# A change to a kernel

A Trainium2 kernel in Tile. Each change is traced through the code before it is run; then its result is given, and at the end why.

## The inputs

From the reference program:

~~~python
D_MODEL = 2048
BATCH = 1
SEQ = 256
DEPTH = 1
D_MIX = D_MODEL
D_SSD = D_MIX // 2
SSD_HEAD_DIM = 64
SSD_HEADS = D_SSD // SSD_HEAD_DIM
SSD_GROUPS = 2
SSD_HEADS_PER_GROUP = SSD_HEADS // SSD_GROUPS
SSD_STATE = 128
SSD_CONV = 5
SSD_CHUNK = 128
SSD_CONV_DIM = D_SSD + 2 * SSD_GROUPS * SSD_STATE
D_POOL = D_MIX - D_SSD
POOL_WINDOWS = (2, 4, 8, 16)
POOL_GROUPS = len(POOL_WINDOWS)
POOL_GROUP_DIM = D_POOL // POOL_GROUPS
D_IN_PROJ = D_SSD + SSD_CONV_DIM + 2 * SSD_HEADS + D_POOL
D_FF = 5632
FFN_CONV = 3
D_PLE = 256
EPS = 1e-6
F32 = jnp.float32
DEPTH_2 = 2
N_MIXERS = 2
N_FOX_LAYERS = (DEPTH_2 + 1) // 2
N_RET_LAYERS = DEPTH_2 // 2
FOX_HEAD_DIM = 128
FOX_HEADS = D_MODEL // FOX_HEAD_DIM
FOX_WIDTH = FOX_HEADS * FOX_HEAD_DIM
FOX_BLOCK = 128
FOX_IN_COLS = 4 * FOX_WIDTH + FOX_HEADS
RET_QK_DIM = 256
RET_HEADS = D_MODEL // RET_QK_DIM
RET_V_DIM = 2 * RET_QK_DIM
RET_QK_WIDTH = RET_HEADS * RET_QK_DIM
RET_V_WIDTH = RET_HEADS * RET_V_DIM
RET_CHUNK = 128
def setup_inputs(seed=0):
    out = dict(first_inputs(seed))
    for name, value in second_inputs(seed + 1).items():
        if name != "x":
            out[name + "_2"] = value
    return out
def setup_inputs(seed=0):
    import zlib
    import numpy as np
    out = dict(_drawn_inputs(seed))
    spreads = {}
    factors = {'mix_norm_pre': 2.675,
     'mix_norm_post': 3.727,
     'ssd_conv_b': 3.243,
     'ssd_norm': 5.015,
     'ffn_norm_pre': 3.505,
     'ffn_norm_post': 4.981,
     'ffn_conv_b': 5.13,
     'ple_norm_pre': 8.0,
     'ple_norm_post': 5.334,
     'fox_q_gain_2': 8.0,
     'fox_k_gain_2': 8.0,
     'ssd_d': 4.978}
    for name, (base, spread) in spreads.items():
        noise = np.random.default_rng([zlib.crc32(name.encode()), seed]).standard_normal(out[name].shape)
        drawn = base * np.exp(spread * noise) if base else spread * noise
        out[name] = __import__('jax').numpy.asarray(drawn.astype(out[name].dtype))
    for name, factor in factors.items():
        out[name] = (out[name] * factor).astype(out[name].dtype)
    return out
~~~

## The kernel

This version passes the check below. Parts that the changes do not touch are left out, as marked.

~~~python
import math
from collections import deque
from contextlib import ExitStack
import numpy as np
import concourse.bass as bass
import concourse.tile as tile
from concourse import mybir
from concourse._compat import with_exitstack
F32 = mybir.dt.float32
F32R = mybir.dt.float32r
BF16 = mybir.dt.bfloat16
AF = mybir.ActivationFunctionType
ALU = mybir.AluOpType
AX = mybir.AxisListType
P = 128
S = 256
D = 2048
NSLOT = 25
# ... lines 19 to 24 stand in the diff
def constants():
    i = np.arange(P)
    c1 = np.zeros((P, 1664), np.float32)
    c1[:, 0:128] = i[:, None] <= i[None, :]
    c1[:, 128:256] = i[:, None] >= i[None, :]
    c1[:, 256:384] = i[:, None] > i[None, :]
# ... lines 31 to 33 left out
    for g, k in enumerate((2, 4, 8, 16)):
# ... lines 35 to 52 left out
class Stream:
    def __init__(self, k, order):
        self.k, self.order = k, order
        self.raw, self.pair = {}, {}
        self.nload = self.nsplit = self.ndone = 0
# ... lines 58 to 60 left out
        self.live += [LIVE[-1][1]] * (len(order) + 16 - len(self.live))
    def _load(self):
        i = self.nload
        key, parts, kt, n = self.order[i]
        r = self.k.slot([P, kt, n], F32, "raw")
        for dst, src in parts:
            self.k.nc.sync.dma_start(dst(r), src)
        self.raw[i] = r
        self.nload += 1
    def _split(self):
        i = self.nsplit
        if i not in self.raw:
            self._load()
        key, parts, kt, n = self.order[i]
        r = self.raw.pop(i)
        if kt == 16:
            w = self.k.slot([P, kt, 64], F32R, "few")
            if n < 32:
                self.k.nc.vector.tensor_scalar(w[:, :, n : 32], r, 0.0, None, op0=ALU.mult)
            self.k.nc.scalar.activation(w[:, :, :n], r, AF.Copy)
            self.k.nc.vector.tensor_sub(w[:, :, 32 : 32 + n], r, w[:, :, :n].bitcast(F32))
            self.pair[i] = (w, None)
            self.nsplit += 1
            return
        hi = self.k.slot([P, kt, n], F32R, "hi")
        lo = self.k.slot([P, kt, n], F32R, "lo")
        self.k.nc.scalar.activation(hi, r, AF.Copy)
        self.k.nc.vector.tensor_sub(lo, r, hi.bitcast(F32))
        self.pair[i] = (hi, lo)
        self.nsplit += 1
    def fits(self, pairs, raws):
        d = self.ndone
        for t in range(d, d + max(pairs, 1) + 1):
# ... lines 94 to 99 stand in the diff
            pairs, raws = self.nsplit - self.ndone, self.nload - self.nsplit
            if self.nload < n and raws < 3 and self.fits(pairs, raws + 1):
                self._load()
            elif most and self.nsplit < n and raws and pairs < MAXPAIR and self.fits(pairs + 1, raws):
                self._split()
                most -= 1
            elif self.nload < n and raws < 4 and self.fits(pairs, raws + 1):
                self._load()
            else:
                return
    def get(self, key, ahead=0, most=2):
        i = self.ndone + ahead
        assert self.order[i][0] == key, (self.order[i][0], key)
        while self.nsplit <= i:
            self._split()
        self.pump(most)
        return self.pair[i]
    def done(self):
        del self.pair[self.ndone]
        self.ndone += 1
class Kern:
# ... lines 121 to 124 left out
        self.psp = ctx.enter_context(tc.tile_pool(name="ps", bufs=8, space=bass.MemoryType.PSUM))
# ... lines 126 to 129 left out
    def nm(self, s):
        self.n += 1
        return f"{s}_{self.n}"
    def slot(self, shape, dt, name):
        return self.pool.tile(shape, dt, name=self.nm(name), tag="slot", bufs=NSLOT)
    def temp(self, shape, name="t", dt=F32):
        return self.pool.tile(shape, dt, name=self.nm(name), tag="temp", bufs=NTEMP)
    def tiny(self, shape, name="q"):
        return self.pool.tile(shape, F32, name=self.nm(name), tag="tiny", bufs=NTINY)
    def keep(self, shape, name, dt=F32):
        return self.pool.tile(shape, dt, name=name, tag=name)
    def ps(self, shape, name="ps"):
        return self.psp.tile(shape, F32, name=self.nm(name), tag="ps")
# ... lines 143 to 170 left out
    def fillers(self, fs, pieces):
        self.fill.extend(fs)
        self.left = pieces
    def defer(self, ticks, f):
        self.later.append([ticks, f])
    def tick(self):
        now = [f for n, f in self.later if n <= 1]
        self.later = [[n - 1, f] for n, f in self.later if n > 1]
        for f in now:
            f()
        if self.fill:
            n = -(-len(self.fill) // max(self.left, 1))
            for _ in range(n):
                self.fill.popleft()()
            self.left -= 1
    def drain(self):
        while self.fill:
            self.fill.popleft()()
    def part_a(self, ps, toks, hi, lo, xs, n, first, last, mid=None):
        kt = len(xs)
        for t in toks:
            for q in range(kt):
                if mid and q == kt // 2:
                    mid()
                xh, xl = xs[q][0][:, t * P : (t + 1) * P], xs[q][1][:, t * P : (t + 1) * P]
                o = ps[t][:, :n]
                self.mm(o, xh, hi[:, q, :n], first and q == 0, False)
                self.mm(o, xh, lo[:, q, :n], False, False)
                self.mm(o, xl, hi[:, q, :n], False, last and q == kt - 1)
    def unit_a(self, keys, x, evac, n=512, phased=0, between=None, mid=None):
        W = self.W
        ps = [self.ps([P, 512], "pa") for _ in range(2)]
        m = len(keys)
        np_ = m - phased
        for i in range(np_):
            hi, lo = W.get(keys[i], most=0 if between and not phased and i == 0 else 2)
            self.part_a(ps, (0,), hi, lo, x(i), n, i == 0, i == m - 1)
            if between and not phased and i == 0:
                between()
            self.part_a(ps, (1,), hi, lo, x(i), n, i == 0, i == m - 1)
            W.done()
            if i < m - 1:
                self.tick()
        if phased:
            for j in range(phased):
                i = np_ + j
                hi, lo = W.get(keys[i], ahead=j)
                self.part_a(ps, (0,), hi, lo, x(i), n, i == 0, i == m - 1)
            evac(0, ps[0])
            if between:
                between()
            for j in range(phased):
                i = np_ + j
                hi, lo = W.pair[W.ndone]
                self.part_a(ps, (1,), hi, lo, x(i), n, i == 0, i == m - 1, mid if j == phased - 1 else None)
                W.done()
                if j < phased - 1:
                    W.pump()
            evac(1, ps[1])
            W.pump()
# ... lines 231 to 238 stand in the diff
        ps = [self.ps([P, 2, S], "pb") for _ in range((nt + 1) // 2)]
        m = len(keys)
        for i in range(m):
            hi, lo = W.get(keys[i])
            xs = x(i)
            for q in range(len(xs)):
                xh, xl = xs[q]
                for j in range(nt):
# ... lines 247 to 249 left out
                    e = i == m - 1 and q == len(xs) - 1
                    self.mm(o, hi[:, q, c], xh, f and j % 2 == 0, False)
                    self.mm(o, hi[:, q, c], xl, False, False)
                    self.mm(o, lo[:, q, c], xh, False, e)
            W.done()
# ... lines 255 to 264 stand in the diff
        w, _ = W.get(key)
        for q in range(16):
            xh, xl = x(q // 4)[q % 4]
            self.mm(p[: 32 + m, :S], w[:, q, : 32 + m], xh, q == 0, False)
            self.mm(p[: 32 + m, :S], w[:, q, : 32 + m], xl, False, q == 15)
        W.done()
        W.pump()
        t = self.temp([P, S], "rows")
        self.act(t[: 32 + m], p[: 32 + m, :S], AF.Copy)
        return t
    def new_t(self, name):
# ... lines 276 to 283 stand in the diff
            if xt[i] is None:
                xt[i] = self.slot([P, 2, 4, S], F32R, "xt")
            o = xt[i][:, :, :, t * P : (t + 1) * P]
            self.act(o[:, 0], p, AF.Copy)
            self.nc.vector.tensor_sub(o[:, 1], p, o[:, 0].bitcast(F32))
    def row(self, ap):
        r = self.slot([P, D], F32, "row")
        self.nc.sync.dma_start(r, ap.to_broadcast([P, D]))
        return r
    def evac_rms(self, y, ssq, g, u, t, p):
        c = slice(u * 512, (u + 1) * 512)
        j = self.temp([P, 512], "junk")
        self.act(j, p, AF.Square, accum_out=ssq[:, t, u : u + 1])
        self.nc.vector.tensor_mul(y[t][:, c], p, g[:, c])
    def rms_add(self, h, y, ssq, t):
        r = self.tiny([P, 1], "r")
        self.nc.vector.tensor_reduce(r, ssq[:, t], axis=AX.X, op=ALU.add)
        self.rstd(r, r, 1.0 / D, self.eps6)
        s2 = self.tiny([P, 2], "s2")
# ... lines 303 to 307 left out
    def rms_apply(self, y, h, s2, g, t):
        r = self.tiny([P, 1], "r")
        self.nc.vector.tensor_reduce(r, s2, axis=AX.X, op=ALU.add)
        self.rstd(r, r, 1.0 / D, self.eps6)
# ... lines 312 to 318 left out
    def ln_apply(self, h, bn, g, b, t, done=None):
        mv = self.tiny([P, 2], "mv")
        self.nc.vector.bn_aggr(mv, bn[:, t])
        r = self.tiny([P, 1], "r")
        self.rstd(r, mv[:, 1:2], 1.0, self.eps5)
        for q in range(2):
# ... lines 325 to 327 left out
            if done:
                done(t, c)
    def dump(self, aps):
        o = 0
        flat = self.out.rearrange("a t d -> (a t d)").rearrange("(p f) -> p f", p=P)
        for x in aps:
            n = int(np.prod(x.shape[1:]))
            self.nc.sync.dma_start(flat[: x.shape[0], o : o + n], x.bitcast(F32))
            o += n
    def plan(self):
        a = self.a
        order = []
        def mat(name, w, r0, c0, n=512):
            src = w[r0 : r0 + 512, c0 : c0 + n].rearrange("(k p) n -> p k n", p=P)
            order.append(((name, r0, c0), [(lambda r: r, src)], 4, n))
        def full(name, w, c0, rows=range(0, 2048, 512)):
            for r0 in rows:
                mat(name, w, r0, c0)
        w = a["w_in"][0]
        full("w_in", w, 2592)
        full("w_in", w, 2048)
        full("w_in", w, 1024)
        full("w_in", w, 1536)
        order.append(("dt", [(lambda r: r, w[:, 2560:2592].rearrange("(k p) n -> p k n", p=P))], 16, 32))
        full("w_in", w, 3104)
        full("w_in", w, 0)
# ... lines 354 to 365 stand in the diff
            full("up", w, DFF + 512 * u)
            full("up", w, 512 * u)
        w = a["w_ffn_down"][0]
        for u in range(4):
            full("down", w, 512 * u, range(0, DFF, 512))
        for u in range(4):
            src = a["w_ple"][0][:, 512 * u : 512 * u + 512].rearrange("(k p) n -> p k n", p=P)
            order.append((("ple", u), [(lambda r: r, src)], 2, 512))
            full("gate", a["w_ple_gate"][0], 512 * u)
        w = a["fox_w_in_2"][0]
        full("fox", w, 4096)
        order.append(("f", [(lambda r: r, w[:, 8192:8208].rearrange("(k p) n -> p k n", p=P))], 16, 16))
        for g in range(4):
            if g:
                full("fox", w, 4096 + 512 * g)
            full("fox", w, 512 * g)
            full("fox", w, 2048 + 512 * g)
        for g in range(4):
            full("fox", w, 6144 + 512 * g)
        for u in range(4):
            full("fox_out", a["fox_w_out_2"][0], 512 * u)
        w = a["ret_w_in_2"][0]
        def qk(h):
            for r0 in range(0, 2048, 512):
                order.append(
                    (
                        ("qk", r0, h),
                        [
                            (lambda r: r[:, :, 0:256], w[r0 : r0 + 512, 256 * h : 256 * h + 256].rearrange("(k p) n -> p k n", p=P)),
                            (lambda r: r[:, :, 256:512], w[r0 : r0 + 512, 2048 + 256 * h : 2304 + 256 * h].rearrange("(k p) n -> p k n", p=P)),
# ... lines 396 to 410 left out
    def keys(self, name, c0, rows=range(0, 2048, 512)):
        return [(name, r0, c0) for r0 in rows]
# ... lines 413 to 424 left out
    def vectors(self):
# ... lines 426 to 448 left out
        def place():
            self.act(self.sel, base[:, 256:272], AF.Copy)
            self.act(r[3][0:8].rearrange("i (e q) -> i e q", e=2), dd[0:8].unsqueeze(2).to_broadcast([8, 2, 64]), AF.Copy)
            p = self.ps([P, 512], "cols")
            self.tr(p[:, 0:88], r[0][:88])
            self.tr(p[:, 88:96], r[3][:8])
            self.tr(p[:, 96:184], r[1][:88])
            self.tr(p[:, 184:274], r[2][:90])
            self.act(col, p[:, :274], AF.Copy)
        self.place = place
# ... lines 459 to 466 left out
    def run(self):
        nc, a = self.nc, self.a
        self.W = Stream(self, self.plan())
        h = [self.slot([P, D], F32, "h") for _ in range(2)]
        gr = self.slot([P, D], F32, "g1")
# ... lines 472 to 480 left out
        self.W.pump(0)
        self.vectors()
        gp = [self.ps([P, 512], "g") for _ in range(4)]
        for q in range(4):
            self.mm(gp[q], one[0:1], gr[0:1, 512 * q : 512 * q + 512], True, True)
        xt = self.new_t("xt")
        y = [self.slot([P, D], F32, "y") for _ in range(2)]
        def chain(t):
            s2 = self.tiny([P, 2], "s2")
            for q in range(2):
                c = slice(q * 1024, (q + 1) * 1024)
                self.act(y[t][:, c], h[t][:, c], AF.Square, accum_out=s2[:, q : q + 1])
            r = self.tiny([P, 1], "r")
            nc.vector.tensor_reduce(r, s2, axis=AX.X, op=ALU.add)
            self.rstd(r, r, 1.0 / D, self.eps6)
            for q in range(4):
# ... lines 497 to 504 stand in the diff
        if self.ffn():
            return
        if self.ple():
            return
        if self.fox():
            return
        self.ret()
    def conv5(self, dst, p, i0):
        for j in range(2):
            i = i0 + j
            o, s = dst[:, j], p[:, j]
            self.act(o, s, AF.Identity, scale=self.cw(2, i), bias=self.cb(i))
            for k in (0, 1, 3, 4):
                d = k - 2
                lo, hi = max(0, -d), S - max(0, d)
                self.stt(o[:, lo:hi], s[:, lo + d : hi + d], self.cw(k, i), o[:, lo:hi], ALU.mult, ALU.add)
        self.act(dst, dst, AF.Silu)
    def mixer(self, xt, second):
        nc, a, W = self.nc, self.a, self.W
        x = self.xk(xt)
        cst = self.slot([P, 1664], F32, "cst")
# ... lines 526 to 529 left out
        def f_u(b, p, u):
            g = 2 * u + b
            if b == 0:
                mx[u] = self.slot([P, 2, 4, S], F32R, "mx")
            up = self.slot([P, 2, 272], F32, "up")
            s = self.slot([P, 2, 2, 272], F32, "us")
            nc.gpsimd.memset(up[:, :, 0:8], 0.0)
            nc.gpsimd.memset(up[:, :, 264:272], 0.0)
            self.act(up[:, :, 8:264], p, AF.Copy)
# ... lines 539 to 551 left out
            hi, lo = mx[u][:, 0, 2 * b : 2 * b + 2], mx[u][:, 1, 2 * b : 2 * b + 2]
            self.act(hi, v, AF.Copy)
            nc.vector.tensor_sub(lo, v, hi.bitcast(F32))
        ut = [None, None]
        def ev_u(t, p):
            ut[t] = self.temp([P, 512], "ut")
            self.act(ut[t], p, AF.Copy)
        def f_ut():
            for b in range(2):
                p = self.ps([P, 2, S], "uT")
                for j in range(2):
                    for t in range(2):
# ... lines 564 to 571 stand in the diff
        self.unit_b(self.keys("w_in", 2048), x, lambda b, p: self.conv5(bc[:, 2 * b : 2 * b + 2], p, 8 + 2 * b))
# ... lines 573 to 579 stand in the diff
        sm2 = self.slot([P, 4, 512], F32, "sm2")
        btok, stf, stb = sm2[:, 0], sm2[:, 1], sm2[:, 2]
        sr = self.slot([P, 4, 512], F32R, "sr")
        rr = sr[:, 0]
        selp = sr[:, 1:3].rearrange("p a (i m) -> p (a i) m", m=P)
        def f_dt():
# ... lines 586 to 588 left out
            v = self.tiny([P, 64], "v")
# ... lines 590 to 593 left out
            ea = self.tiny([P, 32], "ea")
            self.act(ea, self.alog, AF.Exp)
            da = self.tiny([P, 64], "da")
# ... lines 597 to 600 left out
            self.act(selp.rearrange("p i (e q) -> p i e q", e=2),
                     self.sel.bitcast(F32).rearrange("p (i e) -> p i e", e=2).unsqueeze(3).to_broadcast([P, 8, 2, 64]), AF.Copy)
        def f_cb():
# ... lines 604 to 612 left out
        def f_btok():
# ... lines 614 to 618 left out
        def f_acum():
# ... lines 620 to 636 left out
            for d in range(2):
                v = pr[32 * d : 32 * d + 16, 0:256].rearrange("p (c l) -> p c l", c=2)
                hi = rr[32 * d : 32 * d + 16].rearrange("p (c d l) -> p c d l", c=2, d=2)[:, :, d]
                lo = rr[64 + 32 * d : 80 + 32 * d].rearrange("p (c d l) -> p c d l", c=2, d=2)[:, :, d]
                self.act(hi, v, AF.Copy)
                nc.vector.tensor_sub(lo, v, hi.bitcast(F32))
        def f_xdt(g):
# ... lines 644 to 647 left out
                p = self.ps([P, 4, P], "xt")
# ... lines 649 to 662 left out
        def f_state(g):
            for d, o in ((0, stf), (1, stb)):
                p = self.ps([P, 512], "st")
                self.mm(p, btok[:, 256 * g + 128 * d : 256 * g + 128 * d + 128], st["dx"][d], True, True)
                self.act(o, p, AF.Copy)
# ... lines 668 to 713 left out
                st["ssq"] = self.ps([P, 512], "ssq")
            self.mm(st["ssq"][:, :S], ones, st.pop(("sq", i)), j == 0, j == 3)
        def f_norm(g):
            rs = self.temp([P, S], "rs")
            self.rstd(rs, st["ssq"][:, :S], 1.0 / 512.0, self.eps6)
            nc.vector.tensor_mul(xs[:, 4 * g : 4 * g + 4], xs[:, 4 * g : 4 * g + 4], rs.unsqueeze(1).to_broadcast([P, 4, S]))
            yt[g] = self.slot([P, 2, 4, S], F32R, "yt")
            for j in range(4):
                i = 4 * g + j
                hi, lo = yt[g][:, 0, j], yt[g][:, 1, j]
                self.act(hi, xs[:, i], AF.Copy, scale=self.snorm(i))
                self.stt(lo, xs[:, i], self.snorm(i), hi.bitcast(F32), ALU.mult, ALU.subtract)
        zt = [None, None]
        def f_z(b, p, u):
            if b == 0:
                zt[u] = self.slot([P, 4, S], F32, "zt")
            self.act(zt[u][:, 2 * b : 2 * b + 2], p, AF.Silu)
        def f_pool(g):
            whi, wlo = st["pool"]
            p = self.ps([P, 2, S], "pool")
            for o in range(2):
                for k in range(2):
                    xh, xl = mx[g // 2][:, 0, 2 * (g % 2) + k], mx[g // 2][:, 1, 2 * (g % 2) + k]
                    c = slice(o * P, (o + 1) * P)
                    self.mm(p[:, o], whi[:, 2 * g + k, c], xh, o == 0 and k == 0, False)
                    self.mm(p[:, o], whi[:, 2 * g + k, c], xl, False, False)
                    self.mm(p[:, o], wlo[:, 2 * g + k, c], xh, False, k == 1)
            if g % 2 == 0:
                yt[2 + g // 2] = self.slot([P, 2, 4, S], F32R, "yt")
            for o in range(2):
                i = 2 * g + o
                hi, lo = yt[2 + i // 4][:, 0, i % 4], yt[2 + i // 4][:, 1, i % 4]
                self.act(hi, p[:, o], AF.Copy, scale=self.pscale(i))
                self.stt(lo, p[:, o], self.pscale(i), hi.bitcast(F32), ALU.mult, ALU.subtract)
        def seq(*f):
            return lambda: [g() for g in f]
# ... lines 750 to 802 stand in the diff
            self.rms_apply(y, h, s2, g2, t)
        self.xt = xt = self.new_t("xt")
        self.unit_a(self.keys("w_out", 1536), yk, end, phased=4, mid=lambda: self.to_t(y[0], xt, 0))
        self.y = y
        return False
    def ffn(self):
        nc, a, W = self.nc, self.a, self.W
        h, y, xt = self.h, self.y, self.xt
        x = self.xk(xt)
        hs = []
        for u in range(11):
            val = [None, None]
            if u == 0:
                vt = [None, None]
                def ev(t, p):
                    vt[t] = self.temp([P, 512], "vt")
                    self.act(vt[t], p, AF.Copy)
                def vtr():
                    for b in range(2):
                        val[b] = self.ps([P, 2, S], "val")
                    for t in range(2):
                        for j in range(4):
                            self.tr(val[j // 2][:, j % 2, t * P : (t + 1) * P], vt[t][:, j * P : (j + 1) * P])
                self.unit_a(self.keys("up", DFF), x, ev, phased=4, between=lambda: self.to_t(y[1], xt, 1))
                del y
# ... lines 828 to 839 stand in the diff
                    o, s = t[:, j], p[:, j]
                    self.act(o, s, AF.Identity, scale=self.fw(1, i), bias=self.fb(i))
                    self.stt(o[:, 1:], s[:, : S - 1], self.fw(0, i), o[:, 1:], ALU.mult, ALU.add)
                    self.stt(o[:, : S - 1], s[:, 1:], self.fw(2, i), o[:, : S - 1], ALU.mult, ALU.add)
                self.act(t, t, AF.Gelu_apprx_tanh)
                nc.vector.tensor_mul(t, t, val[b])
                hi, lo = hu[:, 0, 2 * b : 2 * b + 2], hu[:, 1, 2 * b : 2 * b + 2]
                self.act(hi, t, AF.Copy)
                nc.vector.tensor_sub(lo, t, hi.bitcast(F32))
            self.unit_b(self.keys("up", 512 * u), x, eg)
        self.xt = None
        if self.stop == "up":
            self.dump([t.rearrange("p a b c -> p (a b c)")[:, :1024] for t in hs[:4]])
            return True
        g = self.row(a["ffn_norm_post"])
        g2 = self.row(a["ple_norm_pre"])
        y = [self.slot([P, D], F32, "y") for _ in range(2)]
        ssq = self.tiny([P, 2, 4], "ssq")
# ... lines 858 to 864 stand in the diff
            self.rms_apply(y, h, s2, g2, t)
        pt = self.temp([P, 2, S], "p")
        nc.sync.dma_start(pt, a["p"][0, 0].rearrange("(t p) c -> p t c", p=P))
        self.pp = pp = self.slot([P, 2, 2, S], F32R, "pT")
        def f_p():
# ... lines 870 to 873 left out
            self.act(pp[:, 0], p, AF.Copy)
            nc.vector.tensor_sub(pp[:, 1], p, pp[:, 0].bitcast(F32))
        self.defer(2, f_p)
        self.xt = xt = self.new_t("xt")
        self.unit_a(self.keys("down", 1536, rows), hk, end, phased=4, mid=lambda: self.to_t(y[0], xt, 0))
        self.y = y
        return False
    def ple(self):
        nc, a, W = self.nc, self.a, self.W
        h, y = self.h, self.y
        xt, pp = self.xt, self.pp
        x = self.xk(xt)
        g = self.row(a["ple_norm_post"])
        yn = [self.slot([P, D], F32, "yn") for _ in range(2)]
        ssq = self.tiny([P, 2, 4], "ssq")
        pk = [(pp[:, 0, q], pp[:, 1, q]) for q in range(2)]
        self.xt = xt2 = self.new_t("xt")
        for u in range(4):
            hi, lo = W.get(("ple", u))
# ... lines 893 to 899 stand in the diff
                nc.vector.tensor_mul(yn[t][:, c], s, pl[t])
                self.act(s, yn[t][:, c], AF.Square, accum_out=ssq[:, t, u : u + 1])
                nc.vector.tensor_mul(yn[t][:, c], yn[t][:, c], g[:, c])
                if u == 3:
                    r = self.tiny([P, 1], "r")
                    nc.vector.tensor_reduce(r, ssq[:, t], axis=AX.X, op=ALU.add)
                    self.rstd(r, r, 1.0 / D, self.eps6)
                    for q in range(2):
                        c = slice(q * 1024, (q + 1) * 1024)
                        self.stt(h[t][:, c], yn[t][:, c], r, h[t][:, c], ALU.mult, ALU.add)
            self.unit_a(self.keys("gate", 512 * u), x, ev, phased=4 if u in (0, 3) else 0,
                        between=(lambda: self.to_t(y[1], xt, 1)) if u == 0 else None,
                        mid=(lambda: self.to_t(h[0], xt2, 0)) if u == 3 else None)
        self.y = None
        if self.stop == "ple":
            self.dump(h)
            return True
        return False
    def fox(self):
        nc, a, W = self.nc, self.a, self.W
        h = self.h
        xt = self.xt
        x = self.xk(xt)
        vo, qt, kt, yt = {}, {}, {}, {}
        cr = self.slot([P, 512], F32R, "crow")
# ... lines 925 to 928 left out
        def ev_v(g):
            def ev(t, p):
                if t == 0:
                    vo[g] = self.slot([P, 2, 2, 512], F32, "vo")
                self.act(vo[g][:, 0, t], p, AF.Copy)
            return ev
        def ev_qk(d, g, gain, scale):
            st = {}
            def ev(t, p):
                if t == 0:
                    d[g] = self.slot([P, 2, 4, S], F32R, "qk")
                sq = self.tiny([P, 4], "sq")
                j = self.temp([P, 512], "junk")
                for e in range(4):
                    c = slice(e * P, (e + 1) * P)
                    self.act(j[:, c], p[:, c], AF.Square, accum_out=sq[:, e : e + 1])
                self.rstd(sq, sq, 1.0 / P, self.eps6)
                if scale != 1.0:
                    nc.vector.tensor_scalar(sq, sq, scale, None, op0=ALU.mult)
                nc.vector.tensor_mul(j.rearrange("p (e q) -> p e q", e=4), p.rearrange("p (e q) -> p e q", e=4),
                                     sq.unsqueeze(2).to_broadcast([P, 4, P]))
                st[t] = j
                if t == 1:
                    self.defer(3, tp)
            def tp():
                for t in range(2):
# ... lines 955 to 957 left out
                    hi, lo = d[g][:, 0, :, t * P : (t + 1) * P], d[g][:, 1, :, t * P : (t + 1) * P]
# ... lines 959 to 1047 left out
        for g in range(4):
            self.unit_a(self.keys("fox", 4096 + 512 * g), x, ev_v(g), phased=0 if g else 4,
                        between=None if g else lambda: self.to_t(h[1], xt, 1))
            if g == 0:
                fr["f"] = self.rows_b("f", x, 16)
                self.defer(2, f_lf)
                self.defer(4, f_c)
            else:
                self.drain()
                self.fillers(att(g - 1), 12)
            self.unit_a(self.keys("fox", 512 * g), x, ev_qk(qt, g, self.qg, P ** -0.5))
            self.unit_a(self.keys("fox", 2048 + 512 * g), x, ev_qk(kt, g, self.kg, 1.0))
        def ev_g(g):
            def ev(b, p):
                if b == 0:
                    yt[g] = self.slot([P, 2, 4, S], F32R, "yt")
                t = self.temp([P, 2, S], "sg")
                self.act(t, p, AF.Silu)
                nc.vector.tensor_mul(t, t, vo[g][:, 1, b].rearrange("p (e q) -> p e q", e=2))
                hi, lo = yt[g][:, 0, 2 * b : 2 * b + 2], yt[g][:, 1, 2 * b : 2 * b + 2]
                self.act(hi, t, AF.Copy)
                nc.vector.tensor_sub(lo, t, hi.bitcast(F32))
            return ev
        self.drain()
        for g in range(4):
            if g == 1:
                self.fillers(att(3), 8)
            if g == 3:
                self.drain()
            self.unit_b(self.keys("fox", 6144 + 512 * g), x, ev_g(g))
        self.xt = xt2 = self.new_t("xt")
        yk = lambda i: [(yt[i][:, 0, q], yt[i][:, 1, q]) for q in range(4)]
# ... lines 1080 to 1086 stand in the diff
            self.unit_a(self.keys("fox_out", 512 * u), yk, ev, phased=4 if u == 3 else 0,
                        mid=(lambda: self.to_t(h[0], xt2, 0)) if u == 3 else None)
        if self.stop == "fox":
            self.dump(h)
            return True
        return False
    def ret(self):
        nc, a, W = self.nc, self.a, self.W
        h = self.h
        xt = self.xt
        x = self.xk(xt)
        rope = self.slot([P, 1024], F32, "rope")
# ... lines 1099 to 1101 left out
        dec = self.slot([P, 8, S], F32, "dec")
        nc.sync.dma_start(dec.rearrange("p h t -> p (h t)"), a["c_decay"])
        vo, qk, yt, fr = {}, {}, {}, {}
        def ev_v(n):
            def ev(t, p):
                if t == 0:
                    vo[n] = self.slot([P, 2, 2, 512], F32R, "v")
                self.act(vo[n][:, 0, t], p, AF.Copy)
                nc.vector.tensor_sub(vo[n][:, 1, t], p, vo[n][:, 0, t].bitcast(F32))
            return ev
        def ev_qk(n):
            def ev(b, p):
                if b == 0:
                    qk[n] = self.slot([P, 2, 4, S], F32R, "qk")
                A = self.temp([P, 2, S], "ra")
                B = self.temp([P, 2, S], "rb")
                nc.vector.tensor_mul(A, p, cs)
                nc.vector.tensor_mul(B, p, sn)
                nc.vector.tensor_sub(A[:, 0], A[:, 0], B[:, 1])
                nc.vector.tensor_add(A[:, 1], A[:, 1], B[:, 0])
                hi, lo = qk[n][:, 0, 2 * b : 2 * b + 2], qk[n][:, 1, 2 * b : 2 * b + 2]
                self.act(hi, A, AF.Copy)
                nc.vector.tensor_sub(lo, A, hi.bitcast(F32))
# ... lines 1125 to 1160 left out
        def ev_g(n):
            st = {}
            def ev(t, p):
                j = self.temp([P, 512], "sg")
                self.act(j, p, AF.Silu)
                nc.vector.tensor_mul(j, j, fr["o", n][:, t])
                st[t] = j
                if t == 1:
                    del fr["o", n]
                    self.defer(2, tp)
            def tp():
                yt[n] = self.slot([P, 2, 4, S], F32R, "yt")
                for t in range(2):
# ... lines 1174 to 1176 left out
                    hi, lo = yt[n][:, 0, :, t * P : (t + 1) * P], yt[n][:, 1, :, t * P : (t + 1) * P]
                    self.act(hi, pt, AF.Copy)
                    nc.vector.tensor_sub(lo, pt, hi.bitcast(F32))
                st.clear()
            return ev
        for n in range(8):
            self.unit_a(self.keys("ret", 4096 + 512 * n), x, ev_v(n), phased=0 if n else 4,
                        between=None if n else lambda: self.to_t(h[1], xt, 1))
            self.unit_b([("qk", r0, n) for r0 in range(0, 2048, 512)], x, ev_qk(n))
            self.defer(2, lambda n=n: f_s(n))
            self.defer(4, lambda n=n: f_o(n))
            if n:
                self.unit_a(self.keys("ret", 8192 + 512 * (n - 1)), x, ev_g(n - 1))
        self.unit_a(self.keys("ret", 8192 + 512 * 7), x, ev_g(7))
        yk = lambda i: [(yt[i][:, 0, q], yt[i][:, 1, q]) for q in range(4)]
        gr, br = self.row(a["ln_gain_2"][1:2]), self.row(a["ln_bias_2"][1:2])
        bn = self.tiny([P, 2, 4, 6], "bn")
        def store(t, c):
# ... lines 1195 to 1201 stand in the diff
            self.unit_a(self.keys("ret_out", 512 * u, rows), yk, ev, phased=4 if u == 3 else 0)
@with_exitstack
def build(ctx: ExitStack, tc: tile.TileContext, aps, out, stop=None):
    ctx.enter_context(tc.manual_schedule())
    Kern(ctx, tc, aps, out, stop).run()
_INS = [
    "x", "p", "mix_norm_pre", "mix_norm_post", "w_in", "ssd_conv_w", "ssd_conv_b", "ssd_dt_bias", "ssd_a_log",
    "ssd_d", "ssd_norm", "pool_w", "pool_scale", "w_out", "ffn_norm_pre", "ffn_norm_post", "w_ffn_up",
# ... lines 1210 to 1213 left out
def kernel(**inputs):
# ... lines 1215 to 1223 left out
    out = nc.dram_tensor("out_0_dram", (1, S, D), F32, kind="ExternalOutput").ap()
# ... lines 1225 to 1228 left out
~~~

## The check

Each version is built for the chip and then run in the instruction-level simulator with its race detector on. The run must end, and the outputs must be finite and agree with the reference within bounds. A version can fail by a data race, a semaphore race, a deadlock, NaN or inf, wrong values, a read of memory that it has not written, or a refusal by the build. The simulator fills memory that was never written with NaN and refuses most reads of bytes that still belong to an earlier tile. Tile gives a tile its slot at its first write; tiles of one tag take their slots in the order in which the code first writes them, while other ready work may be reordered; a deadlock over slots is found when the kernel is built.

## Change 1, to the kernel above

~~~diff
--- before.py
+++ after.py
@@ -19,6 +19,7 @@
 NTEMP = 8
 NTINY = 14
 MAXPAIR = 6
+OUT_ORDER = ((2, 0), (3, 0), (2, 1), (3, 1), (0, 0), (0, 1), (2, 2), (3, 2), (1, 0), (1, 1), (0, 2), (1, 2))
 LIVE = [(1000, 17)]
 DFF = 5632
 ALPHA = 4.0 ** 0.25
@@ -94,6 +95,17 @@
             if self.live[t] + 2 * max(d + pairs - t, 0) + raws + (0 if t < d + pairs else 2) > NSLOT:
                 return False
         return True
+    def split_fine(self):
+        key, parts, kt, n = self.order[0]
+        r = self.raw.pop(0)
+        hi = self.k.slot([P, kt, n], F32R, "hi")
+        lo = self.k.slot([P, kt, n], F32R, "lo")
+        self.pair[0] = (hi, lo)
+        self.nsplit += 1
+        for q in range(kt):
+            self.k.nc.scalar.activation(hi[:, q], r[:, q], AF.Copy)
+            self.k.nc.vector.tensor_sub(lo[:, q], r[:, q], hi[:, q].bitcast(F32))
+            yield
     def pump(self, most=99):
         n = len(self.order)
         while True:
@@ -231,8 +243,10 @@
         else:
             W.pump(1)
             evac(0, ps[0])
-            evac(1, ps[1])
-            W.pump()
+            self.tick()
+            self.defer(1, lambda: evac(1, ps[1]))
+            W.pump(1)
+            return
         self.tick()
     def unit_b(self, keys, x, evac, nt=4):
         W = self.W
@@ -255,10 +269,10 @@
             if i < m - 1:
                 self.tick()
         W.pump(1)
-        for b, p in enumerate(ps):
-            evac(b, p)
-        W.pump()
+        evac(0, ps[0])
         self.tick()
+        self.defer(1, lambda: evac(1, ps[1]))
+        W.pump(1)
     def rows_b(self, key, x, m):
         W = self.W
         p = self.ps([P, 512], "pr")
@@ -276,8 +290,10 @@
         return [None] * 4
     def xk(self, xt):
         return lambda i: [(xt[i][:, 0, q], xt[i][:, 1, q]) for q in range(4)]
-    def to_t(self, src, xt, t):
+    def to_t(self, src, xt, t, step=None):
         for i in range(4):
+            if step and i:
+                next(step)
             p = self.ps([P, 4, P], "tp")
             for q in range(4):
                 self.tr(p[:, q], src[:, (4 * i + q) * P : (4 * i + q + 1) * P])
@@ -354,12 +370,8 @@
         order.append(("pool", [(lambda r: r, a["pool_w"][0].rearrange("g (k p) n -> p (g k) n", p=P))], 8, 256))
         full("w_in", w, 512)
         w = a["w_out"][0]
-        full("w_out", w, 0, (1024, 1536))
-        full("w_out", w, 512, (1024, 1536))
-        for r0 in (0, 512):
-            full("w_out", w, 0, (r0,))
-            full("w_out", w, 512, (r0,))
-        full("w_out", w, 1024)
+        for i, u in OUT_ORDER:
+            full("w_out", w, 512 * u, (512 * i,))
         full("w_out", w, 1536)
         w = a["w_ffn_up"][0]
         for u in range(11):
@@ -497,8 +509,9 @@
                 c = slice(q * 512, (q + 1) * 512)
                 self.stt(y[t][:, c], h[t][:, c], r, gp[q], ALU.mult, ALU.mult)
         chain(0)
-        self.to_t(y[0], xt, 0)
-        self.W.pump(1)
+        fine = self.W.split_fine()
+        self.to_t(y[0], xt, 0, fine)
+        next(fine)
         chain(1)
         if self.mixer(xt, lambda: self.to_t(y[1], xt, 1)):
             return
@@ -564,8 +577,8 @@
                         self.tr(p[:, j, t * P : (t + 1) * P], ut[t][:, (2 * b + j) * P : (2 * b + j + 1) * P])
                 f_u(b, p, 0)
         self.unit_a(self.keys("w_in", 2592), x, ev_u, between=second)
-        self.place()
-        self.defer(1, f_ut)
+        self.defer(1, self.place)
+        self.defer(2, f_ut)
         sm = self.slot([P, 2048], F32, "sm")
         bc = sm[:, 0:1024].rearrange("p (i t) -> p i t", i=4)
         cbm = [sm[:, 1024 + 512 * g : 1536 + 512 * g] for g in range(2)]
@@ -573,7 +586,7 @@
         xs = self.slot([P, 8, S], F32, "xs")
         for u in range(2):
             self.unit_b(self.keys("w_in", 1024 + 512 * u), x,
-                        lambda b, p: self.conv5(xs[:, 4 * u + 2 * b : 4 * u + 2 * b + 2], p, 4 * u + 2 * b))
+                        lambda b, p, u=u: self.conv5(xs[:, 4 * u + 2 * b : 4 * u + 2 * b + 2], p, 4 * u + 2 * b))
         dtr = self.rows_b("dt", x, 32)
         yt = self.new_t("yt")
         st = {}
@@ -750,53 +763,48 @@
         S_, Y_, G_, Q_ = (lambda f: lambda i: (lambda: f(i)))(f_seg), (lambda f: lambda i: (lambda: f(i)))(f_y), \
             (lambda f: lambda i: (lambda: f(i)))(f_gate), (lambda f: lambda i: (lambda: f(i)))(f_ssq)
         none = lambda: None
-        self.fillers([none, f_dt, seq(f_cb, f_btok), f_acum], 4)
+        self.fillers([none, seq(f_cb, f_btok), f_dt, none], 4)
         self.unit_b(self.keys("w_in", 3104), x, lambda b, p: f_u(b, p, 1))
-        self.fillers([lambda: f_xdt(0), S_(0), seq(lambda: f_state(0), S_(1)), seq(Y_(0), S_(2))], 4)
+        self.fillers([f_acum, lambda: f_xdt(0), S_(0), seq(lambda: f_state(0), S_(1))], 4)
         self.unit_b(self.keys("w_in", 0), x, lambda b, p: f_z(b, p, 0))
         st["pool"] = W.get("pool")
         W.done()
-        f_pool(0)
-        f_pool(1)
-        f_pool(2)
-        f_pool(3)
-        self.fillers([seq(Y_(1), S_(3)), seq(Y_(2), lambda: f_xdt(1), G_(0), G_(1)),
-                      seq(Y_(3), Q_(0), Q_(1), S_(4), G_(2)), seq(lambda: f_state(1), G_(3), S_(5), Q_(2))], 4)
+        for g in range(4):
+            f_pool(g)
+        self.fillers([seq(Y_(0), S_(2)), seq(Y_(1), S_(3), lambda: f_xdt(1)), seq(Y_(2), S_(4), lambda: f_state(1)),
+                      seq(Y_(3), S_(5), G_(0), G_(1))], 4)
         self.unit_b(self.keys("w_in", 512), x, lambda b, p: f_z(b, p, 1))
         del xt, x
-        self.fillers([seq(Q_(3), lambda: f_norm(0), Y_(4), S_(6)), seq(Y_(5), S_(7), G_(4)), seq(Y_(6), Q_(4), G_(5)),
-                      seq(Y_(7), Q_(5), G_(6), G_(7)), seq(Q_(6), Q_(7), lambda: f_norm(1))], 5)
+        self.fillers([seq(Y_(4), S_(6), G_(2), G_(3), Q_(0), Q_(1)), seq(Y_(5), S_(7), Q_(2), Q_(3)),
+                      seq(Y_(6), lambda: f_norm(0), G_(4), G_(5)), seq(Y_(7), Q_(4), G_(6)),
+                      seq(Q_(5), G_(7)), seq(Q_(6), Q_(7), lambda: f_norm(1))], 6)
         yk = self.xk(yt)
-        ps = [[self.ps([P, 512], "pa") for _ in range(2)] for _ in range(2)]
-        for u in range(2):
-            for i in (2, 3):
-                hi, lo = W.get(("w_out", 512 * i, 512 * u))
-                self.part_a(ps[u], (0, 1), hi, lo, yk(i), 512, i == 2, False)
-                W.done()
-                W.pump()
-                self.tick()
-        self.drain()
-        if self.stop == "mixer":
-            self.dump([t.rearrange("p a b c -> p (a b c)")[:, :1024] for t in yt])
-            return True
-        self.h = h = [self.slot([P, D], F32, "h") for _ in range(2)]
-        for t in range(2):
-            nc.sync.dma_start(h[t], a["x"][0, t * P : (t + 1) * P])
-        g = self.row(a["mix_norm_post"])
-        g2 = self.row(a["ffn_norm_pre"])
-        y = [self.slot([P, D], F32, "y") for _ in range(2)]
-        ssq = self.tiny([P, 2, 4], "ssq")
-        for i in (0, 1):
-            for u in range(2):
-                hi, lo = W.get(("w_out", 512 * i, 512 * u))
-                self.part_a(ps[u], (0, 1), hi, lo, yk(i), 512, False, i == 1)
-                W.done()
-                W.pump()
-                if i == 1:
-                    for t in range(2):
-                        self.evac_rms(y, ssq, g, u, t, ps[u][t])
-                self.tick()
-        self.unit_a(self.keys("w_out", 1024), yk, lambda t, p: self.evac_rms(y, ssq, g, 2, t, p))
+        ps = {}
+        y = None
+        for n, (i, u) in enumerate(OUT_ORDER):
+            if u not in ps:
+                ps[u] = [self.ps([P, 512], "pa") for _ in range(2)]
+            hi, lo = W.get(("w_out", 512 * i, 512 * u))
+            self.part_a(ps[u], (0, 1), hi, lo, yk(i), 512, i == 2, i == 1)
+            W.done()
+            W.pump(1)
+            if i == 1:
+                if y is None:
+                    y = [self.slot([P, D], F32, "y") for _ in range(2)]
+                    ssq = self.tiny([P, 2, 4], "ssq")
+                for t in range(2):
+                    self.evac_rms(y, ssq, g, u, t, ps[u][t])
+            self.tick()
+            if n == 5:
+                self.drain()
+                if self.stop == "mixer":
+                    self.dump([t.rearrange("p a b c -> p (a b c)")[:, :1024] for t in yt])
+                    return True
+                self.h = h = [self.slot([P, D], F32, "h") for _ in range(2)]
+                for t in range(2):
+                    nc.sync.dma_start(h[t], a["x"][0, t * P : (t + 1) * P])
+                g = self.row(a["mix_norm_post"])
+                g2 = self.row(a["ffn_norm_pre"])
         def end(t, p):
             self.evac_rms(y, ssq, g, 3, t, p)
             s2 = self.rms_add(h, y, ssq, t)
@@ -828,12 +836,12 @@
                 self.y = None
                 self.defer(1, vtr)
             else:
-                def ev(b, p):
+                def ev(b, p, val=val):
                     val[b] = p
                 self.unit_b(self.keys("up", DFF + 512 * u), x, ev)
             hu = self.slot([P, 2, 4, S], F32R, "hid")
             hs.append(hu)
-            def eg(b, p):
+            def eg(b, p, u=u, hu=hu, val=val):
                 t = self.temp([P, 2, S], "g")
                 for j in range(2):
                     i = 4 * u + 2 * b + j
@@ -858,7 +866,7 @@
         hk = lambda i: [(hs[i][:, 0, q], hs[i][:, 1, q]) for q in range(4)]
         rows = range(0, DFF, 512)
         for u in range(3):
-            self.unit_a(self.keys("down", 512 * u, rows), hk, lambda t, p: self.evac_rms(y, ssq, g, u, t, p))
+            self.unit_a(self.keys("down", 512 * u, rows), hk, lambda t, p, u=u: self.evac_rms(y, ssq, g, u, t, p))
         def end(t, p):
             self.evac_rms(y, ssq, g, 3, t, p)
             s2 = self.rms_add(h, y, ssq, t)
@@ -893,7 +901,7 @@
             pl = [self.ps([P, 512], "pl") for _ in range(2)]
             self.part_a(pl, (0, 1), hi, lo, pk, 512, True, True)
             W.done()
-            def ev(t, p):
+            def ev(t, p, u=u, pl=pl):
                 c = slice(u * 512, (u + 1) * 512)
                 s = self.temp([P, 512], "sig")
                 self.act(s, p, AF.Sigmoid)
@@ -1080,7 +1088,7 @@
         gr, br = self.row(a["ln_gain_2"][0:1]), self.row(a["ln_bias_2"][0:1])
         bn = self.tiny([P, 2, 4, 6], "bn")
         for u in range(4):
-            def ev(t, p):
+            def ev(t, p, u=u):
                 self.evac_ln(h, bn, u, t, p)
                 if u == 3:
                     self.ln_apply(h, bn, gr, br, t)
@@ -1195,7 +1203,7 @@
             nc.sync.dma_start(self.out[0, t * P : (t + 1) * P, c], h[t][:, c])
         rows = range(0, 4096, 512)
         for u in range(4):
-            def ev(t, p):
+            def ev(t, p, u=u):
                 self.evac_ln(h, bn, u, t, p)
                 if u == 3:
                     self.ln_apply(h, bn, gr, br, t, store)
~~~

### Trace

1. Hunks in order.
   - `OUT_ORDER`: twelve (i, u) pairs.
   - `split_fine`: a generator that splits order entry 0 by k-tile (tag "slot").
   - `unit_a`, unphased tail: `evac(0)`, `tick`, `defer(1, evac 1)`, `W.pump(1)`, return.
   - `unit_b` tail: the same form.
   - `to_t`: optional `step`.
   - `plan`: w_out rows follow `OUT_ORDER`, then u=3.
   - `run`: `to_t` takes `fine`.
   - Mixer: `place` and `f_ut` are deferred, `u=u` is bound, the fillers are regrouped, and the w_out loop is rewritten (PSUM tag "ps", 8 banks).
   - `ffn`, `ple`, `fox`, `ret`: loop variables become default arguments.

2. `split_fine`. Does it split all four k-tiles before `W.get`? `to_t` calls `next(step)` at i=1, 2, 3, and `next(fine)` follows, making four. kt is 4, so q=0..3 are all issued. `self.W.pump(0)` runs earlier with raws=0, so `_load` fills raw[0]; `nsplit` becomes 1 at the first `next`. The subtract's operands are r and hi in SBUF, as in `_split`. This closes.

3. `OUT_ORDER` against `plan`: `full("w_out", w, 512 * u, (512 * i,))` gives key ("w_out", 512i, 512u), which is what the loop asks for. u=0 comes as i=2, 3, 0, 1; u=1 as 2, 3, 0, 1; u=2 as 2, 3, 0, 1. The start flag `i == 2` and the stop flag `i == 1` are therefore first and last for each u. Accumulators: 2 banks at n=0, 4 at n=2, 6 at n=6. The drain at n=5 precedes the third pair. `g` and `h` are set at n=5, and the first `evac_rms` is at n=8. The names hold.

4. Deferred evacuation, general rule. `tick` takes `now` before running anything and rebinds `self.later` first, so an evac that itself calls `defer` is not lost. A deferred evac runs at the next tick, which in an unphased unit follows i=0. The question for each consumer is whether a tick comes before its read.

5. Mixer consumers.
   - After w_in 2592, the first tick of unit_b 2048 runs `ev_u(1)` then `place`, and the second runs `f_ut`, which reads ut[1] after its write. `conv5` at the unit's end reads columns that `place` wrote.
   - bc's second half lands at the first tick of the next unit; `f_cb` comes in unit 3104.
   - xs[6:8] lands at tick 1 of 3104, before `f_xdt`.
   - `f_u(1, p, 1)` lands in unit 0, before `f_pool`.
   - zt[0][2:4] lands at tick 1 of unit 512; G_(0) is in its fourth filler.
   - zt[1][2:4] lands at n=0, before that tick's filler.

   These close.

6. Filler order. Is `f_state(1)` safe where it now stands? `f_state(g)` does `self.act(o, p, AF.Copy)` over all of `stf` and `stb`, which are one [P, 512] pair shared by both groups. Before, Y_(3) preceded state(1). Now `seq(Y_(2), S_(4), lambda: f_state(1))` precedes `seq(Y_(3), ...)`. S_(0) used to run before state(0), so S does not read the states; G_(3) used to run after state(1), so G does not read group 0's either. That leaves Y as the reader, though `f_y` itself is left out. If Y_(3) reads its own columns of stf, it now gets group 1's. This would give finite wrong values and is likely, but it rests on lines not printed.

7. `ffn`. `val[1] = p` is set at the first tick of the following unit_b, before its `eg(0)`. The u, hu and val bindings are by default argument. hs[10]'s second half is written at the first tick of down u=0, long before i=10. Down u=3 is `phased=4` with 11 keys, so np_ = 7 and the loop ticks seven times; u=2's `evac_rms(t=1)` therefore runs before `end`. Closed.

8. Mixer u=3: `phased=4` with 4 keys, np_ = 0, so no tick precedes `end`. Is an evac pending? The preceding loop calls `evac_rms` directly, and the `f_z` evac went at n=0. Nothing is pending.

9. `ple`. The call is `phased=4 if u in (0, 3) else 0`, with four keys ("gate", rows 0 to 1536).
   - u=0: phased, `evac(0)` and `evac(1)` are both immediate, then the final tick.
   - u=1: unphased; `ev(0)` and a tick, then `ev(1)` is deferred.
   - u=2: after i=0 the tick runs u=1's `ev(1)`. At the end, `ev(0)`, tick, `self.defer(1, lambda: evac(1, ps[1]))`, return. Pending: u=2, t=1.
   - u=3: m=4, phased=4, `np_ = m - phased` = 0.

   Does any tick run before u=3's `evac(1, ps[1])`? The only ticks are `if i < m - 1: self.tick()` inside `for i in range(np_)`, which has zero trips, and the final `self.tick()` after the if/else. The phased branch holds `W.get`, `part_a`, `evac(0, ps[0])`, `between`, `W.done`, `W.pump`, `evac(1, ps[1])` and `W.pump`. `Stream.pump` only calls `_load` and `_split`; `to_t`, used as `mid`, calls no tick; nor does the `W.get(("ple", u))` and `part_a` at the loop's head. So none does.

10. Consequence. At u=3, t=1, `ev` runs `nc.vector.tensor_reduce(r, ssq[:, t], axis=AX.X, op=ALU.add)` over ssq[:, 1, 0:4]. Column 2 is written only by `accum_out=ssq[:, t, u : u + 1]` in u=2's `ev(1)`, which is emitted afterwards. `ssq` is a fresh `tiny([P, 2, 4])`, and column 2 of its t=1 half has no writer yet. Then `self.stt(h[t][:, c], yn[t][:, c], r, ...)` reads yn[1][:, 1024:1536], also written only by the pending evac. Tile orders accesses by the order in which they are traced; a later write does not become an earlier read's producer. The slots of "tiny" and "slot" have served earlier tiles, so these bytes are either another tile's or never written. The read is refused on any schedule.

11. PSUM there: u=2's pl[1] and ps[1] are still held, plus pl and ps for u=3, six banks, with `tp` tiles that are evacuated in turn. That fits 8, so the build need not stop first.

12. `fox`. kt's `ev(1)` runs at tick 1 of the next V unit, `tp` three ticks later at that unit's final tick, and `att` is queued after that: closed. fox_out u=3 is again phased=4 over 4 keys, with u=2's `ev(1)` pending, so `ln_apply(h, bn, ..., 1)` aggregates bn[:, 1] without the u=2 entry: the same fault a second time.

13. `ret`. ret_out has 8 rows, so np_ = 4 and ticks precede the end. `f_s` at tick 2 follows the `ev_qk` evac at tick 1. yt[7] is written at tick 3 of u=0, before i=7. Closed.

14. Weighing. The `ple` read in step 10 follows from printed lines alone and stops the run when reached. The state overwrite of step 6 would be seen only when the outputs are compared, so it comes later. Forecast: a read in `ple` of ssq and yn columns whose only writer is still deferred.

Verdict before the run: it reads memory that it has not written, or goes out of bounds (chance of passing: 3 in 100).

### Result

The version read memory that it had not written, or went out of bounds.

~~~text
RuntimeError: Attempt to read data for sbuf tensor ssq_881_9398 (id: 738) accessed memory that's partially uninitialized
~~~

## Trying a fix

Steps 9, 10 and 12 hold: `ssq_881_9398` is `ple`'s statistics tile, lacking u=2, t=1; 738 is only its id. One tick in a fully phased `unit_a` covers `ple` and `fox_out`. Step 6's likely overwrite is mended by placing `f_state(1)` after `Y_(3)`.

~~~diff
--- before.py
+++ after.py
@@ -229,4 +229,6 @@
                 hi, lo = W.get(keys[i], ahead=j)
                 self.part_a(ps, (0,), hi, lo, x(i), n, i == 0, i == m - 1)
+                if j == 0 and np_ == 0:
+                    self.tick()
             evac(0, ps[0])
             if between:
@@ -772,6 +774,6 @@
         for g in range(4):
             f_pool(g)
-        self.fillers([seq(Y_(0), S_(2)), seq(Y_(1), S_(3), lambda: f_xdt(1)), seq(Y_(2), S_(4), lambda: f_state(1)),
-                      seq(Y_(3), S_(5), G_(0), G_(1))], 4)
+        self.fillers([seq(Y_(0), S_(2)), seq(Y_(1), S_(3), lambda: f_xdt(1)), seq(Y_(2), S_(4)),
+                      seq(Y_(3), lambda: f_state(1), S_(5), G_(0), G_(1))], 4)
         self.unit_b(self.keys("w_in", 512), x, lambda b, p: f_z(b, p, 1))
         del xt, x
~~~

The pending u=2 evacuation is now emitted before u=3's `evac(0)` and `evac(1)`, so `ssq`, `yn` and `bn` have their writers. The other fully phased units have no filler or deferred work pending. `f_state(1)` still precedes `Y_(4)`, but keeps the `dx` tiles alive across `Y_(3)`. The left-out `f_y`, a slot deadlock from that longer life, and a value error first seen at comparison remain the risks; they look small. Chance of passing: 85 in 100.

The patched version passed the check.

The pass confirms that the added tick cures the read in `ple`; the patched version was not run on a chip. `u=2`'s second evacuation stays deferred, but no longer past the first k-group of `u=3`. A `self.tick()` before the `u=3` call in `ple` and `fox` would also do. The `f_state(1)` move rests on a guess at the left-out `f_y`, and neither it nor the `fox_out` case was tested alone.

## Why change 1 failed

The deciding rule, that memory never written may as a rule not be read, comes from the check's description. Before the change, the unphased tail of `unit_a` called `evac(1, ps[1])` at once, so every column of the statistics had its writer traced before the last unit reduced them.

A chip would be harmed too: the code issues the reduction before its producer, so leftover bytes would enter `r` and `h[1]` (not run).

The trace in hindsight. Steps 9 and 10 decided it, and both hold.

Step 6 rested on the left-out `f_y`. The patched version puts `f_state(1)` after `Y_(3)`, so it lacks that order; whether the failing order gives wrong values was not shown, since the simulator stopped before outputs were compared. The case in step 12, `fox_out` at u=3, was not reached in the failing version, and the new tick removes it as well. The run also settles that the build did not stop first, which step 11 had weighed by a count of PSUM banks.

To carry over. When an evacuation is deferred to a later tick, count the ticks between the defer and the first reader of its results for every form of the following unit, including one where `phased` equals the number of keys and the ticking loop makes no trip.
